# A change to a kernel

A Trainium2 kernel in Tile for eight cores. Each change is traced through the code before it is run; then its result is given, and at the end why.

## The inputs

From the reference program:

~~~python
D_MODEL = 1024
BATCH = 1
SEQ = 512
DEPTH = 2
HEAD_DIM = 64
N_HEADS = D_MODEL // HEAD_DIM
A_GROUPS = ((128, 1), (512, 4), (2048, 16))
A_HEADS_PER_GROUP = N_HEADS // 4
A_HEADS = A_HEADS_PER_GROUP * len(A_GROUPS)
B_HEADS = N_HEADS - A_HEADS
GRID_W = 64
NA_ROWS_MAX = 8
NA_COLS = 16
NA_QCOLS = 16
T5_BUCKETS = 32
T5_MAX_DIST = 1024
CONV_WIDTH = 31
N_EXPERTS = 16
N_GROUPS = 4
TOP_K = 2
D_EXPERT = 512
ALPHA = (2 * DEPTH) ** 0.25
BETA = (8 * DEPTH) ** -0.25
LN_EPS = 1e-5
NEG = -1e30
kernel_name = "hybrid_dilated_natten_conformer_moe_encoder"
_drawn_inputs = setup_float32
def setup_float32(seed: int = 0) -> dict:
    key = jax.random.key(0)
    ks = jax.random.split(key, 24)
    f32 = jnp.float32
    d = D_MODEL
    n_even = (DEPTH + 1) // 2
    n_odd = DEPTH // 2
    def nrm(k, shape, scale):
        return jax.random.normal(k, shape, f32) * scale
    return {
        'x': nrm(ks[0], (BATCH, SEQ, d), 1.0),
        'w_in_attn': nrm(ks[1], (n_even, d, 3 * d), d ** -0.5),
        'w_out_attn': nrm(ks[2], (n_even, d, d), d ** -0.5 * BETA),
        'rel_bias': nrm(ks[3], (T5_BUCKETS, A_HEADS), 0.2),
        'rpb_2d': nrm(ks[4], (n_even, B_HEADS, 2 * NA_ROWS_MAX - 1, 2 * NA_COLS - 1), 0.2),
        'w_pw1': nrm(ks[5], (n_odd, d, 2 * d), d ** -0.5),
        'b_pw1': nrm(ks[6], (n_odd, 2 * d), 0.02),
        'w_dw': nrm(ks[7], (n_odd, CONV_WIDTH, d), CONV_WIDTH ** -0.5),
        'b_dw': nrm(ks[8], (n_odd, d), 0.02),
        'conv_ln_g': 1.0 + nrm(ks[9], (n_odd, d), 0.05),
        'conv_ln_b': nrm(ks[10], (n_odd, d), 0.02),
        'w_pw2': nrm(ks[11], (n_odd, d, d), d ** -0.5 * BETA),
        'b_pw2': nrm(ks[12], (n_odd, d), 0.02),
        'ln_mix_g': 1.0 + nrm(ks[13], (DEPTH, d), 0.05),
        'ln_mix_b': nrm(ks[14], (DEPTH, d), 0.02),
        'ln_ffn_g': 1.0 + nrm(ks[15], (DEPTH, d), 0.05),
        'ln_ffn_b': nrm(ks[16], (DEPTH, d), 0.02),
        'w_router': nrm(ks[17], (d, N_EXPERTS), d ** -0.5),
        'router_bias': nrm(ks[18], (N_EXPERTS,), 0.01),
        'w_gate': nrm(ks[19], (DEPTH, N_EXPERTS, d, D_EXPERT), d ** -0.5),
        'w_up': nrm(ks[20], (DEPTH, N_EXPERTS, d, D_EXPERT), d ** -0.5),
        'w_down': nrm(ks[21], (DEPTH, N_EXPERTS, D_EXPERT, d), D_EXPERT ** -0.5 * BETA),
    }
def setup_float32(seed=0):
    import zlib
    import numpy as np
    out = dict(_drawn_inputs(seed))
    spreads = {}
    factors = {'rel_bias': 3.398,
     'rpb_2d': 3.16,
     'b_pw1': 8.0,
     'b_dw': 3.338,
     'conv_ln_b': 3.807,
     'b_pw2': 3.007,
     'conv_ln_g': 2.758}
    for name, (base, spread) in spreads.items():
        noise = np.random.default_rng([zlib.crc32(name.encode()), seed]).standard_normal(out[name].shape)
        drawn = base * np.exp(spread * noise) if base else spread * noise
        out[name] = __import__('jax').numpy.asarray(drawn.astype(out[name].dtype))
    for name, factor in factors.items():
        out[name] = (out[name] * factor).astype(out[name].dtype)
    return out
def setup_inputs():
    return {k: jnp.asarray(v).astype(jnp.bfloat16) for k, v in setup_float32(0).items()}
~~~

## The kernel

This version passes the check below. Parts that the changes do not touch are left out, as marked.

~~~python
import math
from contextlib import ExitStack
import ml_dtypes
import numpy as np
import concourse.bass as bass
from concourse import mybir
BF = mybir.dt.bfloat16
F32 = mybir.dt.float32
# ... lines 9 to 15 stand in the diff
GROUP = [list(range(8))]
S, D, H = 512, 1024, 512
ALPHA = 4 ** 0.25
EPS = 1e-5
NEG = -1e30
CAP = 128
TAPS = 31
SIDE_BANKS = ("warm", "tvp", "pwt", "rsump", "lnp", "pos", "cnt", "pgs", "pmean", "pR", "pvar", "lgt")
def input_shard_spec():
    e = ("core_a", "core_b", "hbm")
    return {
        "w_gate": (None, e, None, None),
        "w_up": (None, e, None, None),
# ... lines 29 to 32 left out
def _bucket_onehot():
    rel = np.arange(1024) - 511
    n = np.abs(rel)
    nf = np.maximum(n, 1).astype(np.float32)
    large = 8 + (np.log(nf / np.float32(8)) / np.float32(math.log(1024 / 8)) * np.float32(8)).astype(np.int32)
    large = np.minimum(large, 15)
    b = np.where(rel > 0, 16, 0) + np.where(n < 8, n, large)
    return (np.arange(32)[:, None] == b[None, :]).astype(np.float32)
def _masks():
    d = np.arange(896)[None, :] + np.arange(128)[:, None] - 511
    out = []
    for dil in (1, 4, 16):
        out.append((d % dil == 0) & (np.abs(d) <= 64 * dil))
    w0 = np.clip((127 - np.arange(128)) % 64 - 8, 0, 48)[:, None]
    k = np.arange(896)[None, :] % 64
    out.append((k >= w0) & (k < w0 + 16))
    return np.where(np.stack(out), 0.0, NEG)
def kernel(tc, ins, outs):
    with tc.manual_schedule():
        with ExitStack() as es:
            _kernel(tc, ins, outs, es)
def _kernel(tc, ins, outs, es):
    nc = tc.nc
    bf16 = ml_dtypes.bfloat16
    PE, DV, AC, PL = nc.tensor, nc.vector, nc.scalar, nc.gpsimd
    idx = np.arange(128)
    eye = np.eye(128, dtype=np.float32)
    anti = eye[::-1]
    ahi = float(np.float32(ALPHA).astype(bf16))
    alo = float(np.float32(ALPHA - ahi).astype(bf16))
# ... lines 63 to 69 stand in the diff
                            pairm * np.where(idx < 64, 1.0, -1.0)[:, None]], 1).astype(np.float32)
    cf_d = nc.inline_tensor(np.ascontiguousarray(cf_np), name="c_f32")
    onehot_d = nc.inline_tensor(_bucket_onehot().astype(bf16), name="c_onehot")
    masks_d = nc.inline_tensor(_masks().astype(bf16), name="c_masks")
    pid = nc.sync.partition_id()
    vpid = nc.vector.partition_id()
    snap = nc.sync.snap
    wp = es.enter_context(tc.sbuf_pool(name="wp", bufs=1))
    sp = es.enter_context(tc.sbuf_pool(name="sp", bufs=1))
    ap2 = es.enter_context(tc.sbuf_pool(name="ap2", bufs=3))
# ... lines 80 to 82 left out
    dma = nc.sync.dma_start
    spilling = []
    def ps(name, dt=F32):
        shape = [128, 512] if dt == F32 else [128, 1024]
        if spilling or name.startswith(SIDE_BANKS):
            return pq.tile(shape, dt, name=name, tag="s")
        return pp.tile(shape, dt, name=name, tag="b")
    def after(ins_, *on):
        for o in on:
            tc.add_manual_dep(ins_.ins, o.ins.name, mybir.DependencyInfo(mybir.DependencyClass.Sync, mybir.DependencyReason.DATA), reason="load order")
    class Exchange:
        def __init__(self, *bufs):
            self.cm = tc.collective(replica_groups=GROUP, shared_outs=list(bufs), sems=len(bufs))
            self.cc = self.cm.__enter__()
            self.bufs, self.n = bufs, 0
        def send(self, in_ap, out_ap=None, **kw):
            sem, full = self.cc.sems[self.n], self.bufs[self.n]
            self.n += 1
            inc = self.cc.remote_dma_broadcast_einops(full if out_ap is None else out_ap, in_ap, remote_sem=sem, **kw)
            self.cc.wait_inc(sem, inc, acquire=[full])
            if self.n == len(self.bufs):
                self.cm.__exit__(None, None, None)
# ... lines 105 to 114 stand in the diff
    warm_in = wp.tile([128, 512], BF, name="warm_in")
    DV.memset(warm_in[:], 0.0)
    DV.memset(relb[:], 0.0)
    def warm(n):
        p = ps(f"warm{len(warmed)}")
        warmed.append(n)
        for _ in range(n):
            PE.matmul(p[:], warm_in[:, 0:128], warm_in[:], start=True, stop=True)
# ... lines 123 to 140 stand in the diff
    offs = (pid * 128 + isb * 1536, pid * 128 + isb * 1024 + 768, pid * 128 + isb * 512 + 1536)
    wi = ins["w_in_attn"]
    def load_win(n):
# ... lines 144 to 156 stand in the diff
    trans_x(1)
    for i in range(2):
        p = ps(f"tvp{i}")
        PE.matmul(p[0:16, :], relb[:], oneh[:, i * 512:i * 512 + 512], start=True, stop=True)
        DV.tensor_copy(tvs[:, i * 512:i * 512 + 512], p[0:16, :])
    dma(tv[0:12, :], tvs[0:12, :])
    trans_x(2)
    trans_x(3)
    load_win(1)
    mask = T([128, 896], "mask", BF, "P")
    dma(mask[:], masks_d[bass.ds(snap(pid // 2), 1), :, :].rearrange("o p k -> (o p) k"))
    bw = T([128, 2, 896], "bw", BF, "ysend")
    for hh in range(2):
        row = tv[bass.ds(snap(pid * 2 + hh), 1), :]
        src = bass.AP(row.tensor, row.offset, [[1, 128], [1, 896]])
        dma(bw[:, hh, :], src)
    dma(cf[:], cf_d[:])
    wdw = wp.tile([32, 128], BF, name="wdw")
    DV.memset(wdw[:], 0.0)
    dma(wdw[0:TAPS, :], ins["w_dw"][0, :, :])
    x_own = sp.tile([128, 512], BF, name="x_own")
    xo = x[0, :, :].rearrange("(t s a) (h c) -> s h t a c", t=4, s=8, h=2)
    for h in range(2):
        dma(x_own[h * 64:h * 64 + 64, :], xo[bass.ds(pid, 1), h, :, :, :].rearrange("o t a c -> (o t) a c"))
    wout = wp.tile([128, 8, D], BF, name="wout", tag="w16")
    wov = ins["w_out_attn"][0, :, :].rearrange("(k p) d -> p k d", p=128)
    for i in range(4):
        dma(wout[:, 2 * i:2 * i + 2, :], wov[:, 2 * i:2 * i + 2, :])
    def bc_half(ap1d, name, tag=None):
        t = wp.tile([128, 512], BF, name=name, tag=tag or name)
        for h in range(2):
            dma(t[h * 64:h * 64 + 64, :], ap1d[:, h * 512:h * 512 + 512].broadcast_to([64, 512]))
        return t
    lng, lnb = [None] * 4, [None] * 4
    def load_ln(i):
        key = "ln_ffn" if i % 2 else "ln_mix"
        lng[i] = bc_half(ins[key + "_g"][i // 2:i // 2 + 1, :], f"lg{i}", f"lg{i % 2}")
        lnb[i] = bc_half(ins[key + "_b"][i // 2:i // 2 + 1, :], f"lb{i}", f"lb{i % 2}")
    load_ln(0)
    wr = wp.tile([128, 8, 16], BF, name="wr")
    dma(wr[:], ins["w_router"][:, :].rearrange("(k p) e -> p k e", p=128))
    lcol = wp.tile([128, 2, 2, 8], BF, name="lcol")
    for l in range(2):
        for i, key in enumerate(("ln_mix_g", "ln_mix_b")):
            dma(lcol[:, l, i, :], ins[key][l, :].rearrange("(r c) -> c r", c=128))
    rbias = wp.tile([64, 16], BF, name="rbias")
    dma(rbias[:], ins["router_bias"][:].rearrange("(o e) -> o e", o=1).broadcast_to([64, 16]))
    W = {}
    def moe_tile(l, key):
        kk, n = (4, 1024) if key == "w_down" else (8, 512)
        W[key, l] = wp.tile([128, 2, kk, n], BF, name=f"{key}{l}", tag=f"{key}{l}")
    def load_moe(l, key, e, part, gate=()):
        t = W[key, l]
        kk = t.shape[2] // 2
        ks = slice(part * kk, part * kk + kk)
        d_ = dma(t[:, e, ks, :], ins[key][l, e, :, :].rearrange("(k p) n -> p k n", p=128)[:, ks, :])
        after(d_, *gate)
    for key in ("w_gate", "w_up", "w_down"):
        moe_tile(0, key)
    for part in range(2):
        load_moe(0, "w_gate", 0, part)
    def vproj(t):
        p = ps(f"v{t}")
# ... lines 220 to 224 left out
    for c0, c1 in ((384, 896), (0, 384)):
        DV.tensor_tensor(bw[:, :, c0:c1], bw[:, :, c0:c1], mask[:, c0:c1].unsqueeze(1).broadcast_to([128, 2, c1 - c0]), op=A.add)
    qT = sp.tile([128, S], BF, name="qT")
    kT = sp.tile([128, S], BF, name="kT")
    for n, dst in ((0, qT), (1, kT)):
        p = ps(f"qk{n}")
        for k in range(8):
            PE.matmul(p[:], win[:, k, n, :], xT[:, k, :], start=(k == 0), stop=(k == 7))
        if n == 0:
            AC.mul(dst[:], p[:], 0.125)
        else:
            AC.copy(dst[:], p[:])
    warm(3)
    pw = ps("pwt", BF)
# ... lines 239 to 249 stand in the diff
    prs, poss = {}, {}
    last_exp = {}
    def att_s(i):
        t, hh = divmod(i, 2)
        st = osend[:, t, 128:136].bitcast(F32)
        p = ps(f"s{i}")
        hs = slice(hh * 64, hh * 64 + 64)
        PE.matmul(p[:], anti_, bw[:, hh, 384 - 128 * t:896 - 128 * t], start=True, stop=False)
        PE.matmul(p[:], qT[hs, t * 128:t * 128 + 128], kT[hs, :], start=False, stop=True)
        nm = st[:, 2 + hh:3 + hh]
        DV.tensor_reduce(nm, p[:], axis=AX.X, op=A.max, negate=True)
        pr = ap2.tile([128, 512], BF, name="pr")
        last_exp[i] = AC.activation(pr[:], p[:], F.Exp, bias=nm, scale=1.0)
        prs[i] = pr
    def att_t(i):
        pT = ps(f"pT{i}", BF)
        for kt in range(4):
            PE.transpose(pT[:, kt * 128:kt * 128 + 128], prs[i][:, kt * 128:kt * 128 + 128], ident)
        pts = ap2.tile([128, 4, 128], BF, name="pts")
        (DV.tensor_copy if i % 2 else AC.copy)(pts[:], pT[:, 0:512].rearrange("p (k q) -> p k q", k=4))
        prs[i] = pts
    def att_o(i):
        t, hh = divmod(i, 2)
        if hh == 0:
            poss[t] = ps(f"o{t}")
# ... lines 275 to 288 left out
    ex.send(osend[:].bitcast(U32), rearrange="R (S a) t f -> S (t a) R f", sizes={"a": 16})
    wrg = wp.tile([128, 2, 8, 16], F32, name="wrg")
    rsum = wp.tile([64, 2, 2, 16], F32, name="rsum")
    prs_ = ps("rsump")
    warm(8)
    for l in range(2):
        PL.tensor_tensor(wrg[:, l], wr[:], lcol[:, l, 0, :].unsqueeze(2).broadcast_to([128, 8, 16]), op=A.mult)
        for i in range(2):
            c0 = (2 * l + i) * 16
            for k in range(8):
                PE.matmul(prs_[0:64, c0:c0 + 16], lcol[:, l, i, k:k + 1].broadcast_to([128, 64]), wr[:, k, :], start=(k == 0), stop=(k == 7))
# ... lines 300 to 310 left out
    AC.activation(ee[:], ee[:], F.Exp)
    es_ = sp.tile([64, 3, 2, 2], F32, name="es_")
    DV.tensor_tensor(es_[:], ee[:], sv, op=A.mult)
    den = sp.tile([64, 2, 2], F32, name="den")
    DV.tensor_reduce(den[:].rearrange("p r h -> p (r h)"), es_[:].rearrange("p g r h -> p (r h) g"), axis=AX.X, op=A.add)
    DV.reciprocal(den[:], den[:])
    DV.tensor_tensor(wt[:, 0:12].rearrange("p (g r) -> p g r", g=3), ee[:].rearrange("p g r h -> p g (r h)"),
                     den[:].rearrange("p r h -> p (r h)").unsqueeze(1).broadcast_to([64, 3, 4]), op=A.mult)
# ... lines 319 to 322 left out
    pT = ps("oTp", BF)
    mproj = [ps(f"mproj{q}")[:, 0:256] for q in range(2)]
# ... lines 325 to 327 left out
    warm(6)
    for i in range(2):
        rs = slice(4 * i, 4 * i + 4)
        DV.tensor_tensor(oc[:, 8 * i:8 * i + 8, :].rearrange("p (r h) c -> p r h c", h=2), ov[:, rs],
                         wv_[:, rs].unsqueeze(3).broadcast_to([64, 4, 2, 64]), op=A.mult)
        for r in range(4 * i, 4 * i + 4):
            PE.transpose(pT[:, r * 64:r * 64 + 64], oc[:, 2 * r:2 * r + 2, :].rearrange("p h c -> p (h c)"), ident[0:64, 0:64])
        AC.copy(oT[:, rs, :], pT[:, 256 * i:256 * i + 256].rearrange("p (r c) -> p r c", r=4))
    AC.copy(rsum[:].rearrange("p l i e -> p (l i e)"), prs_[0:64, 0:64])
    for l in range(2):
        DV.tensor_scalar(rsum[:, l, 0, :], rsum[:, l, 0, :], -1.0, None, op0=A.mult)
    def col_pair(out_t, lhs, rhs, q, stop):
        for h in range(2):
            c0 = h * 512 + q * 256
            PE.matmul(out_t[h * 64:h * 64 + 64, :], lhs, rhs[:, c0:c0 + 256], start=False, stop=stop)
    for q in range(2):
        for r in range(8):
            col_pair(mproj[q], oT[:, r, :], wout[:, r, :], q, r == 7)
# ... lines 346 to 355 stand in the diff
    def ln_eps(i):
        p = ps(f"lnp{i}")
        PE.matmul(p[:, 0:3], pairm_, epsf[:, 0:3], start=True, stop=False)
        return p
    def ln_rstd(p, mv, i):
        PE.matmul(p[:, 0:2], pairm_, mv[:], start=False, stop=False)
        PE.matmul(p[:, 2:3], difm_, mv[:, 0:1], start=False, stop=True)
        ve = T([128, 2], f"ve{i}")
        rstd = T([128, 1], f"rstd{i}")
        DV.tensor_copy(ve[:], p[:, 1:3])
        DV.scalar_tensor_tensor(ve[:, 0:1], ve[:, 1:2], ve[:, 1:2], ve[:, 0:1], op0=A.mult, op1=A.add)
        PL.tensor_tensor(rstd[:], ve[:, 0:1], nhalf[:, 0:1], op=A.pow)
        mean = T([128, 1], f"mean{i}")
        DV.tensor_copy(mean[:], p[:, 0:1])
        return mean, rstd
    def ln_center(y, mean, i):
        z = T([128, 512], f"z{i}", F32, "lz")
        for q in range(2):
# ... lines 374 to 381 stand in the diff
            AC.copy(yc[:, q * 256:q * 256 + 256], y[q])
        mv = ln_stats(y, i)
        pl = ln_eps(i)
        p = ps(f"ycT{l}")
        for j in range(4):
            PE.transpose(p[:, j * 128:j * 128 + 128], yc[:, j * 128:j * 128 + 128], eyef)
        ycT = T([128, 4, 2, 64], f"ycT{l}", F32, "xf")
        for q in range(2):
            AC.copy(ycT[:, 2 * q:2 * q + 2], p[:, q * 256:q * 256 + 256].rearrange("p (j h c) -> p j h c", j=2, h=2))
        mean, rstd = ln_rstd(pl, mv, i)
        lg = ps(f"lgt{l}")
        for j in range(4):
            for h in range(2):
                PE.matmul(lg[0:64, 0:16], ycT[:, j, h, :], wrg[:, l, h * 4 + j, :], start=(j == 0 and h == 0), stop=(j == 3 and h == 1))
        warm(9)
        z = ln_center(y, mean, i)
        tl = T([64, 16], f"tl{l}")
        DV.scalar_tensor_tensor(tl[:], rsum[:, l, 0, :], mean[0:64, :], lg[0:64, 0:16], op0=A.mult, op1=A.add)
# ... lines 400 to 407 stand in the diff
        sel = T([64, 16], f"sel{l}")
        DV.tensor_tensor(sel[:], sc[:], rbias[:], op=A.add)
        s4 = sel[:].rearrange("p (g a b) -> p g a b", g=4, a=2)
        pr6 = T([64, 4, 6], f"pr6{l}")
        DV.tensor_tensor(pr6[:, :, 0:4].rearrange("p g (b c) -> p g b c", b=2), s4[:, :, 0, :].unsqueeze(3).broadcast_to([64, 4, 2, 2]),
                         s4[:, :, 1, :].unsqueeze(2).broadcast_to([64, 4, 2, 2]), op=A.add)
        DV.tensor_tensor(pr6[:, :, 4:6], s4[:, :, :, 0], s4[:, :, :, 1], op=A.add)
        grp = T([64, 4], f"grp{l}")
        gm = T([64, 1], f"gm{l}")
        DV.tensor_reduce(gm[:], pr6[:], axis=AX.XY, op=A.max)
        DV.tensor_reduce(grp[:], pr6[:], axis=AX.X, op=A.max)
        pen = T([64, 4], f"pen{l}")
        DV.tensor_scalar(pen[:], grp[:], gm[:], -1e30, op0=A.is_lt, op1=A.mult)
        v = T([64, 16], f"v_{l}")
        DV.tensor_tensor(v[:].rearrange("p (g a) -> p g a", g=4), sel[:].rearrange("p (g a) -> p g a", g=4),
                         pen[:].unsqueeze(2).broadcast_to([64, 4, 4]), op=A.add)
        m8 = T([64, 8], f"m8{l}")
# ... lines 425 to 432 stand in the diff
        PE.matmul(p, ahi_, hi, start=True, stop=False)
        PE.matmul(p, alo_, hi, start=False, stop=False)
        PE.matmul(p, ahi_, lo, start=False, stop=False)
    def spill(l, count, posf, g2, xg, ysend, base=CAP):
        with tc.If(count > base, name=f"spill{l}_{base}"):
            u = f"{l}_{base}"
            spilling.append(base)
            DV.tensor_scalar(posf[:], posf[:], 1024.0 - base if base == CAP else -float(CAP), None, op0=A.add)
            P = T([128, 8, 2, CAP], f"P{u}", BF, "P")
            for r in range(8):
                DV.tensor_tensor(P[:, r], iota_.unsqueeze(1).broadcast_to([128, 2, CAP]),
                                 posf[:, r].unsqueeze(2).broadcast_to([128, 2, CAP]), op=A.is_equal)
            xe = T([128, 2, 4, 2, CAP], f"xe{u}", BF, "xe")
            for j in range(4):
                for h in range(2):
# ... lines 448 to 471 stand in the diff
                    DV.tensor_tensor(dst, scatter(PT, yd, q, r, u), dst, op=A.add)
# ... lines 473 to 478 stand in the diff
        for dst, w in ((pg, W["w_gate", l]), (pu, W["w_up", l])):
            for m in range(4):
                for k in range(8):
                    PE.matmul(dst[:, m * CAP:m * CAP + CAP], w[:, e, k, m * 128:m * 128 + 128],
                              xe[:, k // 4, k % 4, e, :], start=(k == 0), stop=(k == 7))
        th = T([128, n], f"th{u}{e}", F32, "f2")
        AC.activation(th[:], pg[:, 0:n], F.Tanh, scale=0.5)
        DV.scalar_tensor_tensor(th[:], th[:], 1.0, pg[:, 0:n], op0=A.add, op1=A.mult)
# ... lines 487 to 502 stand in the diff
            for e in range(2):
                for h in range(2):
                    PE.matmul(py[h * 64:h * 64 + 64, rr * 256:rr * 256 + 256], PT[0:CAP, e, r + rr, :],
                              yd[0:CAP, e, h * 512 + q * 256:h * 512 + q * 256 + 256], start=(e == 0), stop=(e == 1))
        return py[:].rearrange("p (r c) -> p r c", r=2)
    def moe(hi, lo, l, xg, gall, hooks):
        yr = [T([128, 8, 256], f"yr{l}{q}", BF, f"yr{q}") for q in range(2)]
        exy = Exchange(yr[0][:], yr[1][:])
        g2 = T([64, 8, 2], f"g2{l}", BF)
        mk = T([64, 8, 2], f"mk{l}", BF)
        gsel = gall[:, :, bass.ds(vpid * 2, 2)]
        got = DV.tensor_scalar(mk[:], gsel, 0.0, None, op0=A.is_gt)
        hooks["routed"](got)
        pos = ps(f"pos{l}")
        PE.matmul(pos[:, 0:16], trim[0:64, :], mk[:].rearrange("p r e -> p (r e)"), start=True, stop=False)
        for r in range(7):
            n = 7 - r
            PE.matmul(pos[:, 2 * r + 2:16].rearrange("p (r e) -> p r e", e=2), ones[0:64, :], mk[:, r:r + 1, :].broadcast_to([64, n, 2]),
                      start=False, stop=(r == 6))
        wsr = T([64, 8], f"wsr{l}")
        DV.reciprocal(wsr[:], gall[:, :, 16])
        DV.scalar_tensor_tensor(g2[:], gsel, 0.5, wsr[:].unsqueeze(2).broadcast_to([64, 8, 2]), op0=A.mult, op1=A.mult)
        posb = T([128, 8, 2], f"posb{l}", BF)
        DV.tensor_scalar(posb[:], pos[:, 0:16].rearrange("p (r e) -> p r e", e=2), 1024.0, None, op0=A.add)
        pcnt = ps(f"cnt{l}")
# ... lines 528 to 536 stand in the diff
        DV.tensor_reduce(most[:], pcnt[0:1, 0:2], axis=AX.X, op=A.max)
        xe = T([128, 2, 4, 2, CAP], f"xe{l}", BF, "xe")
        for j in range(4):
            pa = [ps(f"ga{l}{j}{h}") for h in range(2)]
# ... lines 541 to 568 stand in the diff
                (DV.tensor_copy if (r // 2) % 2 else AC.copy)(ysend[:, q, r:r + 2, :], scatter(PT, yd, q, r, l))
        count = nc.values_load(most[0:1, 0:1], engines=ENGINES, min_val=0, max_val=S)
        y = [ps(f"yacc{l}{q}")[:, 0:256] for q in range(2)]
        for q in range(2):
            c = slice(q * 256, q * 256 + 256)
            residual(y[q], hi[:, c], lo[:, c])
        warm(6)
        spill(l, count, posf, g2, xg, ysend)
        for q in range(2):
            exy.send(ysend[:, q], rearrange="R p S f -> S p R f")
        for q in range(2):
            for r in range(8):
                PE.matmul(y[q], ident, yr[q][:, r, :], start=False, stop=(r == 7))
# ... lines 582 to 591 stand in the diff
    bdw = wp.tile([128, 1], BF, name="bdw")
    cgb = wp.tile([128, 2, 8], BF, name="cgb")
    late = {}
    def load_conv():
        for n in range(2):
            o = snap(pid * 128 + n * 1024)
            dma(wpw1[:, :, n, :], ins["w_pw1"][0, :, bass.ds(o, 128)].rearrange("(k p) c -> p k c", p=128))
            dma(bpw1[:, n:n + 1], ins["b_pw1"][0, bass.ds(o, 128)].rearrange("(c o) -> c o", o=1))
        dma(bdw[:], ins["b_dw"][0, :].rearrange("(c o) -> c o", o=1))
        dma(cgb[:, 0, :], ins["conv_ln_g"][0, :].rearrange("(r c) -> c r", c=128))
        dma(cgb[:, 1, :], ins["conv_ln_b"][0, :].rearrange("(r c) -> c r", c=128))
        late["bpw2"] = bc_half(ins["b_pw2"][0:1, :], "bpw2")
    def load_pw2():
        t = wp.tile([128, 8, D], BF, name="wpw2", tag="w16")
        v = ins["w_pw2"][0, :, :].rearrange("(k p) d -> p k d", p=128)
        for i in range(4):
            dma(t[:, 2 * i:2 * i + 2, :], v[:, 2 * i:2 * i + 2, :])
        late["wpw2"] = t
    def routed0(got):
        for part in range(2):
            load_moe(0, "w_up", 1, part, (got,))
        for e in range(2):
            for part in range(2):
                load_moe(0, "w_down", e, part)
        load_ln(1)
        load_conv()
# ... lines 618 to 647 stand in the diff
    bp = T([128, 3], "bp")
    DV.tensor_copy(bp[:, 0:1], bpw1[:, 0:1])
    DV.tensor_scalar(bp[:, 1:2], bpw1[:, 1:2], 0.5, None, op0=A.mult)
    DV.tensor_copy(bp[:, 2:3], bdw[:])
    up = T([128, 544], "up", BF, "osend")
    DV.memset(up[:], 0.0)
    cr = T([128, 8, 64], "cr", BF, "vx")
# ... lines 655 to 666 stand in the diff
    sg = T([128, 512], "sg", F32, "f2")
# ... lines 668 to 679 stand in the diff
    cv = T([128, 8, 64], "cv", BF, "sq")
    th = T([128, 8, 64], "cth", F32, "yr0")
    for i in range(2):
        AC.activation(sq[:, 4 * i:4 * i + 4], cr[:, 4 * i:4 * i + 4], F.Square)
    pm = ps("pmean")
    pmr = ps("pmeanr")
    for r in range(8):
        PE.matmul(pm[0:64, 0:1], cr[:, r, :], ones[:, 0:1], start=(r == 0), stop=(r == 7))
    for r in range(8):
        PE.matmul(pmr[:, 0:64], ones, cr[:, r, :], start=(r == 0), stop=(r == 7))
    pv = ps("pvar")
    for r in range(8):
        PE.matmul(pv[0:64, 0:1], sq[:, r, :], onef[:, 0:1], start=(r == 0), stop=(r == 7))
    warm(3)
    ms = T([64, 4], "ms")
    mean = T([128, 64], "cmean")
    DV.tensor_scalar(ms[:, 0:1], pm[0:64, 0:1], -1.0 / 1024, None, op0=A.mult)
    DV.tensor_scalar(mean[:], pmr[:, 0:64], -1.0 / 1024, None, op0=A.mult)
    DV.tensor_scalar(ms[:, 1:2], ms[:, 0:1], ms[:, 0:1], -1.0, op0=A.mult, op1=A.mult)
    for i in range(2):
        q = slice(4 * i, 4 * i + 4)
        DV.tensor_tensor(xcg[:, q], cr[:, q], mean[:].unsqueeze(1).broadcast_to([128, 4, 64]), op=A.add)
    DV.tensor_scalar(ms[:, 1:2], ms[:, 1:2], EPS, None, op0=A.add)
    DV.scalar_tensor_tensor(ms[:, 2:3], pv[0:64, 0:1], 1.0 / 1024, ms[:, 1:2], op0=A.mult, op1=A.add)
    PL.tensor_tensor(ms[:, 3:4], ms[:, 2:3], nhalf[0:64, 0:1], op=A.pow)
    DV.tensor_tensor(xcg[:], xcg[:], cgb[:, 0, :].unsqueeze(2).broadcast_to([128, 8, 64]), op=A.mult)
    dg = T([64, 64], "dg")
    DV.tensor_scalar(dg[:], eyef[0:64, 0:64], ms[:, 3:4], None, op0=A.mult)
    pR = ps("pR")
    PE.matmul(pR[:, 0:64], onef[0:64, :], dg[:], start=True, stop=True)
    for i in range(2):
        q = slice(4 * i, 4 * i + 4)
        DV.tensor_tensor(xcg[:, q], xcg[:, q], pR[:, 0:64].unsqueeze(1).broadcast_to([128, 4, 64]), op=A.mult)
        DV.tensor_tensor(xcg[:, q], xcg[:, q], cgb[:, 1, q].unsqueeze(2).broadcast_to([128, 4, 64]), op=A.add)
        AC.activation(th[:, q], xcg[:, q], F.Tanh)
    for i in range(2):
        q = slice(4 * i, 4 * i + 4)
        DV.scalar_tensor_tensor(cv[:, q], th[:, q], 1.0, xcg[:, q], op0=A.add, op1=A.mult)
    pc2 = [ps(f"pc2{q}")[:, 0:256] for q in range(2)]
    for q in range(2):
        c = slice(q * 256, q * 256 + 256)
        residual(pc2[q], hi2[:, c], lo2[:, c])
        PE.matmul(pc2[q], ident, late["bpw2"][:, c], start=False, stop=False)
    for rr in range(2):
        for q in range(2):
            for r in range(4 * rr, 4 * rr + 4):
# ... lines 726 to 747 stand in the diff
~~~

## The check

Each version is built for the chip and then run in the instruction-level simulator with its race detector on. The run must end, and the outputs must be finite and agree with the reference within bounds. A version can fail by a data race, a semaphore race, a deadlock, NaN or inf, wrong values, a read of memory that it has not written, or a refusal by the build. The simulator fills memory that was never written with NaN and refuses most reads of bytes that still belong to an earlier tile. Tile gives a tile its slot at its first write; tiles of one tag take their slots in the order in which the code first writes them, while other ready work may be reordered; a deadlock over slots is found when the kernel is built. The race detector takes semaphore waits and drains, with what follows from them, as order. Queue order serves between TensorE's matmuls and transposes, except in the row-tile case below; on another engine it does not order a compute instruction's write after an earlier compute instruction's read, whatever the distance. It also counts as data races, when nothing orders them, two engines on one PSUM bank and 32-partition quadrant, reads included; two matmuls from different row tiles of one tiling mode into one bank and quadrant; and two Pool instructions in which different Q7 cores both read or both write the same 16 partitions, the cores being counted from each operand's start partition. A wait on an engine's compute instruction covers its earlier compute instructions. Most reads of SBUF or PSUM bytes last written under another tensor's name are refused, padding included.

## Change 1, to the kernel above

~~~diff
--- before.py
+++ after.py
@@ -9,7 +9,7 @@
 U32 = mybir.dt.uint32
 I32 = mybir.dt.int32
 E_ = mybir.EngineType
-ENGINES = (E_.PE, E_.DVE, E_.Activation)
+ENGINES = (E_.PE, E_.DVE, E_.Activation, E_.Pool)
 A = mybir.AluOpType
 F = mybir.ActivationFunctionType
 AX = mybir.AxisListType
@@ -63,7 +63,8 @@
     dup = (idx[None, :] % 64 == np.arange(128)[:, None]).astype(np.float32)
     tri = (np.arange(128)[:, None] < (idx[None, :] % 64)).astype(np.float32) - 1024.0 * dup
     iota = np.tile(np.arange(CAP, dtype=np.float32)[None, :], (128, 1))
-    cb_np = np.concatenate([eye, anti, ahi * eye, alo * eye, tri, np.ones((128, 128), np.float32), iota], 1)
+    cb_np = np.concatenate([eye, anti, ahi * eye, alo * eye, tri, np.ones((128, 128), np.float32), iota,
+                            (idx[:, None] % 32 + 96 == np.arange(224)[None, :]).astype(np.float32)], 1)
     cb_d = nc.inline_tensor(cb_np.astype(bf16), name="c_bf")
     pairm = 0.5 * ((idx[:, None] % 64) == (idx[None, :] % 64)).astype(np.float32)
     cf_np = np.concatenate([pairm, eye, np.ones((128, 128)), np.full((128, 16), -0.5), np.tile([[0.0, EPS, 0.0, 0.0]], (128, 4)),
@@ -105,10 +106,11 @@
     def T(shape, name, dt=F32, tag=None):
         return sp.tile(shape, dt, name=name, **({"tag": tag} if tag else {}))
     x = ins["x"]
-    cb = wp.tile([128, 768 + CAP], BF, name="cb")
+    cb = wp.tile([128, 992 + CAP], BF, name="cb")
     cf = wp.tile([128, 544], F32, name="cf")
     ident, anti_, ahi_, alo_, trim, ones = (cb[:, i * 128:i * 128 + 128] for i in range(6))
     iota_ = cb[:, 768:768 + CAP]
+    fold_ = cb[:, 768 + CAP:992 + CAP]
     pairm_, eyef, onef, nhalf, epsf = cf[:, 0:128], cf[:, 128:256], cf[:, 256:384], cf[:, 384:400], cf[:, 400:416]
     difm_ = cf[:, 416:544]
     relb = wp.tile([32, 16], BF, name="relb")
@@ -123,18 +125,17 @@
     warmed = []
     oneh = T([32, 1024], "oneh", BF, "xe")
     tv = dp.tile([16, 1024], BF, name="tv")
-    xt_tok = T([128, 4, D], "xt_tok", BF, "xg")
+    xt_tok = [T([128, 2, D], f"xt_tok{i}", BF, f"xg{i}") for i in range(2)]
     xv = x[0, :, :].rearrange("(t p) d -> p t d", p=128)
-    dma(xt_tok[:, 0, :], xv[:, 0, :])
+    dma(xt_tok[0][:, 0, :], xv[:, 0, :])
     dma(cb[:, 0:128], cb_d[:, 0:128])
-    dma(xt_tok[:, 1, :], xv[:, 1, :])
+    dma(xt_tok[0][:, 1, :], xv[:, 1, :])
     dma(relb[:, 0:12], ins["rel_bias"][:, :])
     dma(oneh[:], onehot_d[:])
     for t in range(2, 4):
-        dma(xt_tok[:, t, :], xv[:, t, :])
+        dma(xt_tok[1][:, t - 2, :], xv[:, t, :])
     dma(tv[12:16, :].rearrange("h (a b) -> (h a) b", b=128), warm_in[0:32, 0:128])
     dma(cb[:, 128:], cb_d[:, 128:])
-    dma(tv[12:16, 48:48 + 960].rearrange("h (i s) -> h i s", s=64)[:, :, 0:31], ins["rpb_2d"][0, :, :, :])
     tvs = T([16, 1024], "tvs", BF, "yd")
     win = wp.tile([128, 8, 3, 128], BF, name="win", tag="win")
     isb = snap((pid + 2) // 8)
@@ -144,13 +145,14 @@
         dma(win[:, :, n, :], wi[0, :, bass.ds(snap(offs[n]), 128)].rearrange("(k p) c -> p k c", p=128))
     load_win(2)
     load_win(0)
+    dma(tv[12:16, 48:48 + 960].rearrange("h (i s) -> h i s", s=64)[:, :, 0:31], ins["rpb_2d"][0, :, :, :])
     xT = wp.tile([128, 8, S], BF, name="xT", tag="w_down1")
     vx = sp.tile([128, 4, 2, 65], BF, name="vx")
     DV.memset(vx[:], 1.0)
     def trans_x(t):
         p = ps(f"xTp{t}", BF)
         for k in range(8):
-            PE.transpose(p[:, k * 128:k * 128 + 128], xt_tok[:, t, k * 128:k * 128 + 128], ident)
+            PE.transpose(p[:, k * 128:k * 128 + 128], xt_tok[t // 2][:, t % 2, k * 128:k * 128 + 128], ident)
         (DV.tensor_copy if t % 2 else AC.copy)(xT[:, :, t * 128:t * 128 + 128], p[:].rearrange("p (k c) -> p k c", k=8))
     warm(4)
     trans_x(0)
@@ -239,11 +241,9 @@
     PE.transpose(pw[:, 0:32], wdw[:], ident[0:32, 0:32])
     wdt = sp.tile([128, 32], BF, name="wdt")
     DV.tensor_copy(wdt[:], pw[:, 0:32])
-    diag = wp.tile([128, TAPS, 128], BF, name="diag")
-    for k in range(0, TAPS, 4):
-        n = min(4, TAPS - k)
-        PL.tensor_tensor(diag[:, k:k + n, :], ident.unsqueeze(1).broadcast_to([128, n, 128]),
-                         wdt[:, k:k + n].unsqueeze(2).broadcast_to([128, n, 128]), op=A.mult)
+    diag = wp.tile([128, TAPS, 32], BF, name="diag")
+    PL.tensor_tensor(diag[:], fold_[:, 96:128].unsqueeze(1).broadcast_to([128, TAPS, 32]),
+                     wdt[:, 0:TAPS].unsqueeze(2).broadcast_to([128, TAPS, 32]), op=A.mult)
     osend = sp.tile([128, 4, 136], BF, name="osend")
     orecv = T([64, 8, 136], "orecv", BF)
     ex = Exchange(orecv[:].bitcast(U32))
@@ -346,10 +346,11 @@
     for key, e in (("w_up", 0), ("w_gate", 1)):
         for part in range(2):
             load_moe(0, key, e, part, (comb0,))
+    st_last = []
     def ln_stats(y, i):
         st = T([128, 2, 6], f"bs{i}")
         for q in range(2):
-            DV.bn_stats(st[:, q, :], y[q])
+            st_last[:] = [DV.bn_stats(st[:, q, :], y[q])]
         mv = T([128, 2], f"mv{i}")
         DV.bn_aggr(mv[:], st[:].rearrange("p j s -> p (j s)"))
         return mv
@@ -374,8 +375,9 @@
             c = slice(q * 256, q * 256 + 256)
             DV.scalar_tensor_tensor(z[:, c], y[q], mean[:], lng[i][:, c], op0=A.subtract, op1=A.mult)
         return z
-    def ln_out(out, z, rstd, i):
-        return DV.scalar_tensor_tensor(out, z[:], rstd[:], lnb[i][:], op0=A.mult, op1=A.add)
+    def ln_out(out, z, rstd, i, q):
+        c = slice(q * 256, q * 256 + 256)
+        return DV.scalar_tensor_tensor(out[:, c], z[:, c], rstd[:], lnb[i][:, c], op0=A.mult, op1=A.add)
     def norm_route(y, i, l, hi, lo, gates, exg):
         yc = T([128, 512], f"yc{l}", F32, "f2")
         for q in range(2):
@@ -400,8 +402,8 @@
         DV.scalar_tensor_tensor(tl[:], tl[:], rstd[0:64, :], rsum[:, l, 1, :], op0=A.mult, op1=A.add)
         ex_ = T([64, 16], f"ex{l}")
         AC.activation(ex_[:], tl[:], F.Exp, scale=-1.0)
-        last = ln_out(hi[:], z, rstd, i)
-        exg.send(hi[:], repeat="R p f -> S p R f")
+        ln_out(hi, z, rstd, i, 0)
+        exg.send(hi[:, 0:256], repeat="R p f -> S p R f")
         sc = T([64, 16], f"sc{l}")
         DV.tensor_scalar(sc[:], ex_[:], 1.0, None, op0=A.add)
         DV.reciprocal(sc[:], sc[:])
@@ -425,8 +427,11 @@
         DV.max(m8[:], v[:])
         DV.scalar_tensor_tensor(gates[:, 0:16], v[:], m8[:, 1:2], sc[:], op0=A.is_ge, op1=A.mult, accum_out=gates[:, 16:17])
         exg.send(gates[:], repeat="R p f -> S p R f")
+        last = ln_out(hi, z, rstd, i, 1)
+        exg.send(hi[:, 256:512], repeat="R p f -> S p R f")
         xf = T([128, 512], f"xf{l}", F32, "xf")
-        ln_out(xf[:], z, rstd, i)
+        for q in range(2):
+            ln_out(xf, z, rstd, i, q)
         DV.tensor_tensor(lo[:], xf[:], hi[:], op=A.subtract)
         return last
     def residual(p, hi, lo):
@@ -448,24 +453,19 @@
                     pa = ps(f"ga{u}{j}{h}")
                     hs = slice(h * 64, h * 64 + 64)
                     for r in range(8):
-                        PE.matmul(pa[:, 0:2 * CAP], xg[hs, r, j * 128:j * 128 + 128],
+                        PE.matmul(pa[:, 0:2 * CAP], xg[j // 2][hs, r, j % 2 * 128:j % 2 * 128 + 128],
                                   P[hs, r, :, :].rearrange("p e c -> p (e c)"), start=(r == 0), stop=(r == 7))
                     AC.copy(xe[:, h, j, :, :], pa[:, 0:2 * CAP].rearrange("p (e c) -> p e c", e=2))
-            pgs = ps(f"pgs{u}")
-            for e in range(2):
-                for r in range(8):
-                    PE.matmul(pgs[0:CAP, e:e + 1], P[0:64, r, e, :], g2[:, r, e:e + 1], start=(r == 0), stop=(r == 7))
-            gs = T([128, 2], f"gs{u}")
-            DV.tensor_copy(gs[0:CAP, :], pgs[0:CAP, 0:2])
+            Pg = gated(P, g2, u)
             PT = T([128, 2, 8, 64], f"PT{u}", BF, "PT")
             yd = T([128, 2, D], f"yd{u}", BF, "yd")
             for e in range(2):
                 ppt = ps(f"ppt{u}{e}", BF)
                 for r in range(8):
-                    PE.transpose(ppt[0:CAP, r * 64:r * 64 + 64], P[0:64, r, e, :], ident[0:64, 0:64])
+                    PE.transpose(ppt[0:CAP, r * 64:r * 64 + 64], Pg[:, r, e, :], ident[0:64, 0:64])
                 AC.copy(PT[0:CAP, e, :, :], ppt[0:CAP, 0:512].rearrange("p (r c) -> p r c", r=8))
                 hid = gate_up(l, e, xe, u)
-                down(l, e, hid, gs, yd, u)
+                down(l, e, hid, yd, u)
             for q in range(2):
                 for r in range(0, 8, 2):
                     dst = ysend[:, q, r:r + 2, :]
@@ -473,6 +473,12 @@
             spilling.pop()
             if base + CAP < S:
                 spill(l, count, posf, g2, xg, ysend, base + CAP)
+    def gated(P, g2, u):
+        Pg = T([64, 8, 2, CAP], f"Pg{u}", BF, "Pg")
+        for r in range(0, 8, 2):
+            PL.tensor_tensor(Pg[:, r:r + 2].rearrange("p r e c -> p (r e) c"), P[0:64, r:r + 2].rearrange("p r e c -> p (r e) c"),
+                             g2[:, r:r + 2].rearrange("p r e -> p (r e)").unsqueeze(2).broadcast_to([64, 4, CAP]), op=A.mult)
+        return Pg
     def gate_up(l, e, xe, u):
         n = 4 * CAP
         pg, pu = ps(f"pg{u}{e}"), ps(f"pu{u}{e}")
@@ -487,16 +493,13 @@
         hid = T([128, 4, CAP], f"hid{u}{e}", BF, f"hid{e}")
         DV.tensor_tensor(hid[:], th[:].rearrange("p (m c) -> p m c", m=4), pu[:, 0:n].rearrange("p (m c) -> p m c", m=4), op=A.mult)
         return hid
-    def down(l, e, hid, gs, yd, u):
+    def down(l, e, hid, yd, u):
         for half in range(2):
             py = ps(f"py{u}{e}{half}")
             for m in range(4):
                 PE.matmul(py[0:CAP, :], hid[:, m, :], W["w_down", l][:, e, m, half * 512:half * 512 + 512], start=(m == 0), stop=(m == 3))
             dst = yd[0:CAP, e, half * 512:half * 512 + 512]
-            if half:
-                DV.tensor_scalar(dst, py[0:CAP, :], gs[0:CAP, e:e + 1], None, op0=A.mult)
-            else:
-                AC.activation(dst, py[0:CAP, :], F.Copy, scale=gs[0:CAP, e:e + 1])
+            (DV.tensor_copy if half else AC.copy)(dst, py[0:CAP, :])
     def scatter(PT, yd, q, r, u):
         py = ps(f"ys{u}{q}{r}")
         for rr in range(2):
@@ -528,9 +531,10 @@
         for r in range(8):
             PE.matmul(pcnt[0:1, 0:2], ones[0:64, 0:1], mk[:, r, :], start=(r == 0), stop=(r == 7))
         P = T([128, 8, 2, CAP], f"P{l}", BF, "P")
-        for r in range(0, 8, 2):
-            DV.tensor_tensor(P[:, r:r + 2].rearrange("p r e c -> p (r e) c"), iota_.unsqueeze(1).broadcast_to([128, 4, CAP]),
+        for r in (6, 0, 2, 4):
+            (PL if r == 6 else DV).tensor_tensor(P[:, r:r + 2].rearrange("p r e c -> p (r e) c"), iota_.unsqueeze(1).broadcast_to([128, 4, CAP]),
                              posb[:, r:r + 2].rearrange("p r e -> p (r e)").unsqueeze(2).broadcast_to([128, 4, CAP]), op=A.is_equal)
+        Pg = gated(P, g2, l)
         posf = T([128, 8, 2], f"posf{l}")
         DV.tensor_copy(posf[:], pos[:, 0:16].rearrange("p (r e) -> p r e", e=2))
         most = T([1, 1], f"most{l}", I32)
@@ -541,28 +545,22 @@
             for r in range(8):
                 for h in range(2):
                     hs = slice(h * 64, h * 64 + 64)
-                    PE.matmul(pa[h][:, 0:2 * CAP], xg[hs, r, j * 128:j * 128 + 128],
+                    PE.matmul(pa[h][:, 0:2 * CAP], xg[j // 2][hs, r, j % 2 * 128:j % 2 * 128 + 128],
                               P[hs, r, :, :].rearrange("p e c -> p (e c)"), start=(r == 0), stop=(r == 7))
             for h in range(2):
                 (DV.tensor_copy if h else AC.copy)(xe[:, h, j, :, :], pa[h][:, 0:2 * CAP].rearrange("p (e c) -> p e c", e=2))
         hid = [gate_up(l, 0, xe, l)]
-        pgs = ps(f"pgs{l}")
-        for e in range(2):
-            for r in range(8):
-                PE.matmul(pgs[0:CAP, e:e + 1], P[0:64, r, e, :], g2[:, r, e:e + 1], start=(r == 0), stop=(r == 7))
-        gs = T([128, 2], f"gs{l}")
-        DV.tensor_copy(gs[0:CAP, :], pgs[0:CAP, 0:2])
         PT = T([128, 2, 8, 64], f"PT{l}", BF, "PT")
         ppt = ps(f"ppt{l}", BF)
         for e in range(2):
             for r in range(8):
-                PE.transpose(ppt[0:CAP, e * 512 + r * 64:e * 512 + r * 64 + 64], P[0:64, r, e, :], ident[0:64, 0:64])
+                PE.transpose(ppt[0:CAP, e * 512 + r * 64:e * 512 + r * 64 + 64], Pg[:, r, e, :], ident[0:64, 0:64])
             AC.copy(PT[0:CAP, e, :, :], ppt[0:CAP, e * 512:e * 512 + 512].rearrange("p (r c) -> p r c", r=8))
         hid.append(gate_up(l, 1, xe, l))
         hooks["ffn"]()
         yd = T([128, 2, D], f"yd{l}", BF, "yd")
         for e in range(2):
-            down(l, e, hid[e], gs, yd, l)
+            down(l, e, hid[e], yd, l)
         ysend = T([128, 2, 8, 256], f"ysend{l}", BF, "ysend")
         for q in range(2):
             for r in range(0, 8, 2):
@@ -582,10 +580,10 @@
         return y
     hi1 = sp.tile([128, 512], BF, name="hi1", tag="hi")
     lo1 = sp.tile([128, 512], BF, name="lo1", tag="lo")
-    xg = T([128, 8, 512], "xg0", BF, "xg")
+    xg = [T([128, 8, 256], f"xg0{q}", BF, f"xg{q}") for q in range(2)]
     gall = T([64, 8, 17], "gall0")
     gates = T([64, 17], "gates0")
-    exg = Exchange(xg[:], gall[:])
+    exg = Exchange(xg[0][:], gall[:], xg[1][:])
     norm_route(mproj, 0, 0, hi1, lo1, gates, exg)
     wpw1 = wp.tile([128, 8, 2, 128], BF, name="wpw1", tag="win")
     bpw1 = wp.tile([128, 2], BF, name="bpw1")
@@ -618,30 +616,35 @@
         load_pw2()
         for key in ("w_gate", "w_up", "w_down"):
             moe_tile(1, key)
-        for key in ("w_gate", "w_up"):
-            for e in range(2):
-                for part in range(2):
-                    load_moe(1, key, e, part)
+        for e in range(2):
+            for part in range(2):
+                load_moe(1, "w_gate", e, part)
     nop = lambda *a: None
     p = moe(hi1, lo1, 0, xg, gall, {"routed": routed0, "ffn": nop})
     hi2 = sp.tile([128, 512], BF, name="hi2", tag="hi2")
     xf2 = sp.tile([128, 512], F32, name="xf2", tag="xf")
-    cx = T([128, 8, 512], "cx", BF, "xg")
-    exc = Exchange(cx[:])
+    cx = [T([128, 8, 256], f"cx{q}", BF, f"xg{q}") for q in range(2)]
+    exc = Exchange(cx[0][:], cx[1][:])
     mv = ln_stats(p, 1)
+    for e in range(2):
+        for part in range(2):
+            load_moe(1, "w_up", e, part, (st_last[0],))
     pl = ln_eps(1)
     mean, rstd = ln_rstd(pl, mv, 1)
     warm(5)
     z = ln_center(p, mean, 1)
-    ln_out(hi2[:], z, rstd, 1)
-    ln_out(xf2[:], z, rstd, 1)
-    pT2 = ps("x2Tp", BF)
-    for j in range(4):
-        PE.transpose(pT2[:, j * 128:j * 128 + 128], hi2[:, j * 128:j * 128 + 128], ident)
     x2T = T([128, 512], "x2T", BF, "kT")
-    AC.copy(x2T[:], pT2[:, 0:512])
-    exc.send(x2T[:], repeat="R p f -> S p R f")
-    warm(9)
+    for q in range(2):
+        ln_out(hi2, z, rstd, 1, q)
+        pT2 = ps(f"x2Tp{q}", BF)
+        for j in range(2):
+            c = q * 256 + j * 128
+            PE.transpose(pT2[:, j * 128:j * 128 + 128], hi2[:, c:c + 128], ident)
+        AC.copy(x2T[:, q * 256:q * 256 + 256], pT2[:, 0:256])
+        exc.send(x2T[:, q * 256:q * 256 + 256], repeat="R p f -> S p R f")
+    warm(8)
+    for q in range(2):
+        ln_out(xf2, z, rstd, 1, q)
     lo2 = sp.tile([128, 512], BF, name="lo2", tag="lo")
     DV.tensor_tensor(lo2[:], xf2[:], hi2[:], op=A.subtract)
     DV.tensor_scalar(cgb[:], cgb[:], 0.5, None, op0=A.mult)
@@ -655,12 +658,13 @@
     load_ln(2)
     load_ln(3)
     exr = Exchange(cr[:])
-    cxv = cx[:].rearrange("p r (j h t a) -> p j h t r a", j=4, h=2, t=4)
+    cxv = [cx[q][:].rearrange("p r (j h t a) -> p j h t r a", j=2, h=2, t=4) for q in range(2)]
     pc = [ps("pca"), ps("pcg")]
-    for n in (1, 0):
-        for j in range(4):
-            for h in range(2):
-                first = PE.matmul(pc[n][:], wpw1[:, h * 4 + j, n, :], cxv[:, j, h], start=(j == 0 and h == 0), stop=(j == 3 and h == 1))
+    for q in range(2):
+        for n in (1, 0):
+            for j in range(2):
+                for h in range(2):
+                    first = PE.matmul(pc[n][:], wpw1[:, h * 4 + 2 * q + j, n, :], cxv[q][:, j, h], start=(q == j == h == 0), stop=(q == j == h == 1))
     for e in range(2):
         for part in range(2):
             load_moe(1, "w_down", e, part, (first,))
@@ -668,12 +672,22 @@
     AC.activation(sg[:], pc[1][:], F.Tanh, scale=0.5, bias=bp[:, 1:2])
     DV.tensor_scalar(sg[:], sg[:], 0.5, 0.5, op0=A.mult, op1=A.add)
     DV.scalar_tensor_tensor(up[:, 15:527], pc[0][:], bp[:, 0:1], sg[:], op0=A.add, op1=A.mult)
-    pcv = ps("pcv")
-    for k in range(TAPS):
-        PE.matmul(pcv[:], diag[:, k, :], up[:, k:k + 512], start=(k == 0), stop=(k == TAPS - 1))
-    warm(6)
+    pcv = [ps(f"pcv{r}") for r in range(4)]
+    for k0 in range(0, TAPS, 4):
+        for r in range(4):
+            for c in range(min(4, TAPS - k0)):
+                k, rows = k0 + c, slice(32 * r, 32 * r + 32)
+                PE.matmul(pcv[r][32 * c:32 * c + 32, :], diag[rows, k, :], up[rows, k:k + 512],
+                          start=(k0 == 0), stop=(k + 4 >= TAPS), tile_position=(32 * r, 32 * c))
+    part = T([128, 4, 512], "part", BF, "P")
+    for r in range(4):
+        (DV.tensor_copy if r % 2 else AC.copy)(part[:, r, :], pcv[r][:])
+    pcs = ps("pcs")
+    for r in range(4):
+        PE.matmul(pcs[:], fold_[:, 96 - 32 * r:224 - 32 * r], part[:, r, :], start=(r == 0), stop=(r == 3))
+    warm(5)
     cs = T([128, 8, 64], "cs", BF, "qT")
-    AC.activation(cs[:].rearrange("p s (t a) -> p t s a", t=4), pcv[:].rearrange("p (t s a) -> p t s a", t=4, s=8), F.Identity, bias=bp[:, 2:3])
+    AC.activation(cs[:].rearrange("p s (t a) -> p t s a", t=4), pcs[:].rearrange("p (t s a) -> p t s a", t=4, s=8), F.Identity, bias=bp[:, 2:3])
     exr.send(cs[:], rearrange="R c S p -> S c R p")
     sq = T([128, 8, 64], "sq", F32, "lz")
     xcg = T([128, 8, 64], "xcg", F32, "f2")
@@ -726,22 +740,23 @@
                 col_pair(pc2[q], cv[:, r, :], late["wpw2"][:, r, :], q, r == 7)
     hi3 = sp.tile([128, 512], BF, name="hi3", tag="hi")
     lo3 = sp.tile([128, 512], BF, name="lo3", tag="lo")
-    xg3 = T([128, 8, 512], "xg1", BF, "xg")
+    xg3 = [T([128, 8, 256], f"xg1{q}", BF, f"xg{q}") for q in range(2)]
     gall3 = T([64, 8, 17], "gall1")
     gates3 = T([64, 17], "gates1")
-    exg3 = Exchange(xg3[:], gall3[:])
+    exg3 = Exchange(xg3[0][:], gall3[:], xg3[1][:])
     norm_route(pc2, 2, 1, hi3, lo3, gates3, exg3)
     p = moe(hi3, lo3, 1, xg3, gall3, {"routed": nop, "ffn": nop})
     x4 = sp.tile([128, 512], BF, name="x4", tag="hi2")
-    xo4 = T([128, 8, 512], "xo4", BF, "xg")
-    exo = Exchange(xo4[:])
+    xo4 = [T([128, 8, 256], f"xo4{q}", BF, f"xg{q}") for q in range(2)]
+    exo = Exchange(xo4[0][:], xo4[1][:])
     mv = ln_stats(p, 3)
     pl = ln_eps(3)
     mean, rstd = ln_rstd(pl, mv, 3)
     z = ln_center(p, mean, 3)
-    ln_out(x4[:], z, rstd, 3)
-    exo.send(x4[:], repeat="R p f -> S p R f")
-    od = outs[0][0, :, :].rearrange("(t r a) (h c) -> h t a r c", t=4, r=8, h=2)
-    for h in range(2):
-        for t in range(4):
-            (nc.sync if t % 2 else nc.scalar).dma_start(od[h, t], xo4[h * 64 + t * 16:h * 64 + t * 16 + 16, :, :])
+    od = outs[0][0, :, :].rearrange("(t r a) (h q c) -> h q t a r c", t=4, r=8, h=2, q=2)
+    for q in range(2):
+        ln_out(x4, z, rstd, 3, q)
+        exo.send(x4[:, q * 256:q * 256 + 256], repeat="R p f -> S p R f")
+    for q in range(2):
+        for h in range(2):
+            (nc.scalar if h else nc.sync).dma_start(od[h, q], xo4[q][h * 64:h * 64 + 64, :, :])
~~~

### Trace

1. Hunks in order.
- `ENGINES` gains Pool, so `count` is also loaded there.
- `cb` grows to 992+CAP columns, with `fold_`.
- `xt_tok` splits into two tiles, tags `xg0`/`xg1`. The `rpb_2d` DMA moves later.
- `diag` shrinks to [128, 31, 32] in one Pool instruction.
- `ln_stats` records its last `bn_stats`. `ln_out` works by column half.
- `norm_route` sends hi half 0, gates, hi half 1.
- `gated` builds `Pg` (new tag) on Pool. `gs`/`pgs` go, and `down` only copies.
- P's r=6 block moves to Pool.
- `xg`, `cx`, `xg3` and `xo4` split in two. The `w_up` layer-1 loads move behind `bn_stats`.
- The pointwise matmul loops over q.
- The depthwise convolution becomes 32×32 tiles into four `pcv` banks, then `part` (tag `P`), then `pcs`.
- The output DMAs drop the loop over t.

2. Constants. The columns are 6·128 + 128 + 224 = 1120 = 992 + 128, equal to `cb`. `fold_ = cb[:, 768 + CAP:992 + CAP]` is columns 896..1119. Its entry is 1 where p%32+96 == j. Columns 96:128 give p%32 == c, so `diag[p,k,c]` holds `wdt[p,k]` on c = p%32. The existing `dma(cb[:, 128:], cb_d[:, 128:])` writes all of it under `cb`.

3. Space. `diag` goes from 7936 to 1984 B, `cb` gains 448 and `Pg` adds 8·2·128·2 = 4096. The net is −1408 B before the small `gs` tiles. `part` is 4·512·2 = 4096 B, the same as P. Each `xg` half is 4096 B, and so is each `xt_tok` half (2·1024·2). Space closes.

4. Is the moved `rpb_2d` DMA still after the zero fill and before use? The zero fill of `tv[12:16]` comes first in code, and the `bw` reads through `row` come after `load_win(1)`. The DMA sits between them, on the same `tv` tile. It closes.

5. Exchange pairing. `Exchange(xg[0][:], gall[:], xg[1][:])` indexes buffers by `self.n`. `norm_route` sends `hi[:, 0:256]` (n=0), `gates` (n=1), `hi[:, 256:512]` (n=2), and leaves the context at n=3. The sems are three, one per buffer. Could the second `ln_out` change bytes that the first send is reading? It writes columns 256..511 only, which are disjoint. `exc` and `exo` make two sends with q=0,1 in buffer order. The old occupants of tags `xg0`/`xg1` are last read by the transposes, the gather matmuls (spill included) or the pointwise matmuls, all earlier in code than the next tenant's sends.

6. Gather indices. `xg[j // 2][hs, r, j % 2 * 128:...]`: j=0 is half 0 columns 0..127, j=1 is 128..255, j=3 is half 1 columns 128..255. They match old columns j·128.

7. `gated`. For r=0,2,4,6 it multiplies P[0:64] by `g2`, with operands at partition 0, all SBUF, so GpSimd's lack of a PSUM port does not matter. `g2` is written before `posb`, hence before `gated`. Do Q7 cores cross partitions between the P write and the Pg read? Both start at partition 0, so each core keeps its own 16. Blocks 0, 2 and 4 come from DVE, and Tile supplies that wait. The DVE blocks do not read Pool's output, so no cycle arises. Inside `tc.If` Pool now executes instructions; `values_load(... engines=ENGINES` supplies Pool's register.

8. Are values kept? P is 0/1 and `g2` is bf16, so `Pg` is exact. `PT` is now the gated transpose, and `yd` is the ungated result in bf16. Scatter multiplies them with fp32 accumulation, which is the old product with the rounding in another place. Each transpose reads [64,128] and writes [128,64] bf16, an even run. The removed `gs` has no reader left: both `down` calls lose the argument.

9. `st_last[:] = [...]` mutates a list, so the closure needs no rebinding. `load_moe(1, "w_up", ..., (st_last[0],))` follows `ln_stats(p, 1)`. The `W["w_up", 1]` tile was made in an earlier hook. `bn_stats` depends on yacc, not on these loads, so the SP queue's wait is satisfiable.

10. Pointwise loop. `x2T` column j·128 + token for j=2q+jj goes into `cx[q]`. The weight index `h * 4 + 2 * q + j` agrees: q=1, j=1, h=1 gives 7. `q == j == h == 0` is true once per n, and `== 1` once at its last trip. The two groups have separate banks, so interleaving them clears nothing. Half 1 of `x2T` is copied while half 0 is sent, on disjoint columns.

11. Depthwise tiles. k0=0: r=0..3, c=0..3, `rows` 32r..32r+31, output `pcv[r][32c:32c+32]`, position (32r, 32c), equal to the operands' start partitions. k0=12: k=12..15, neither start nor stop. k0=28: c=0..2, k=28..30, all stop; for c=3 the last is k=27, and 31>=31 stops it. Does `first_mm` for one c clear another c's sums? The Trainium skill's PSUM page makes the zero region bank × written quadrant, and each c owns a quadrant. Do row tiles share a bank? `pcv = [ps(f"pcv{r}") for r in range(4)]` gives each r its own. Every quadrant gets written, so the `part` copies read written data.

12. Fold. For r, column m of `fold_[:, 96-32r:224-32r]` is 1 where m = p%32 + 32r. It sums the four column partials of channel m. The slices run from 96:224 (r=0) to 0:128 (r=3), inside 224. `part` rounds to bf16 before an fp32 sum, a small error. `up[rows, k:k+512]` ends at 542 of 544.

13. PSUM slots. Four `pcv` tiles live together in tag `b`. `pca`/`pcg` are read by `sg`/`up` before the first tap can run. The pool's `bufs` line is left out, so the count is not confirmed. `pcs` waits at most for `pca`/`pcg` or an earlier tile, all read without needing `pcs`.

14. Tag `P`: P0, its spill tiles, then `part`, then P1. Each next tenant's first write depends only on earlier reads. `part` is read by the four `pcs` matmuls, well before P1.

15. Output DMA. `od[h, q]` is [4, 16, 8, 256] (t, a, r, c) and the source is [64, 8, 256]. Is the rank mismatch refused? `x_own[h * 64:h * 64 + 64, :]` already takes a [4, 16, 512] source into [64, 512], so with equal counts a rank mismatch alone is not refused. Element order agrees: partition h·64+t·16+a, then r, then c. The destination cannot merge t with a (131072 against 16·1024 elements), so it keeps four dims, where the printed plain DMAs use at most three. The Trainium skill does not say whether a plain DMA has a dim limit, so this stays a build risk. Columns h·512+q·256+c match the halves.

16. Weighing. No certain fault has appeared. The riskiest new accesses are the row-tiled writes, closed by one `pcv` tile per r. What remains are the four-dim output DMA and the unprinted bank count. The forecast is a pass.

Verdict before the run: it passes the check (chance of passing: 69 in 100).

### Result

The version was refused by the build.

~~~text
AssertionError: tensor_tensor on nc.gpsimd: is_equal with in0 dt.bfloat16, in1 dt.bfloat16 and out dt.bfloat16 has no Pool-engine datapath: with a floating-point out the Pool engine runs only pow, or add, subtract and mult on floating-point inputs (neuron-cc: NCC_IBIR766 "the Pool engine only supports pow/add/subtract/mult for float TensorTensor", or NCC_IXCG966 / NCC_IXCG083 when in0 is a 32- or 64-bit integer); use nc.vector.tensor_tensor
~~~

## Trying a fix

The build refuses a `tensor_tensor` on `nc.gpsimd` with op `is_equal`, bfloat16 inputs and a bfloat16 output: with a floating-point output the Pool engine runs only pow, add, subtract and mult. The change's line `(PL if r == 6 else DV).tensor_tensor(P[:, r:r + 2]...` in `moe` brings it about. Its loop `for r in (6, 0, 2, 4):` takes r = 6 first and hands Pool the comparison of `iota_` (in0, from the BF tile `cb`) with `posb` (in1, BF) into `P` (out, BF). Before the change DV ran all four blocks. A repair can put this comparison on an engine that has it, and the message names `nc.vector.tensor_tensor`. The other printed Pool calls use mult or pow: `diag`, `gated`, `wrg`, `rstd` and `ms`. The spill's `is_equal` already runs on DV, so one line needs mending.

~~~diff
--- before.py
+++ after.py
@@ -533,5 +533,5 @@
         P = T([128, 8, 2, CAP], f"P{l}", BF, "P")
         for r in (6, 0, 2, 4):
-            (PL if r == 6 else DV).tensor_tensor(P[:, r:r + 2].rearrange("p r e c -> p (r e) c"), iota_.unsqueeze(1).broadcast_to([128, 4, CAP]),
+            DV.tensor_tensor(P[:, r:r + 2].rearrange("p r e c -> p (r e) c"), iota_.unsqueeze(1).broadcast_to([128, 4, CAP]),
                              posb[:, r:r + 2].rearrange("p r e -> p (r e)").unsqueeze(2).broadcast_to([128, 4, CAP]), op=A.is_equal)
         Pg = gated(P, g2, l)
~~~

All four blocks of `P` now come from DV, as in the passing kernel, and `gated` on Pool keeps its mult, an op the message allows. The patch adds no tile and no wait cycle. The refusal came while layer 0's `moe` was being built, so later lines are untried: the row-tiled matmuls with `tile_position`, the unprinted bank count behind four `pcv` tiles, and the four-dim output DMA. Those leave a moderate risk. Chance of passing: 66 in 100.

The patched version was refused by the build.

~~~text
ValueError: Unable to balance aps with more than 3 dims for APs out and xo40_4250 with shapes [4, 16, 8, 256] and [64, 8, 1, 256]; aps [[131072, 4], [1024, 16], [16384, 8], [1, 256]] and [[2048, 64], [256, 8], [1, 1], [1, 256]]
Generated at kernel.py:762
ant_traceback:   File "test.py", line 546, in test_kernel
_ret = kernel(tc, ins, outs)
File "kernel.py", line 53, in kernel
_kernel(tc, ins, outs, es)
File "kernel.py", line 762, in _kernel
(nc.scalar if h else nc.sync).dma_start(od[h, q], xo4[q][h * 64:h * 64 + 64, :, :])
[cut]
~~~

### A second try, on top of the first

The run shows the first fault gone: the build passes the comparison in `moe` and stops at kernel.py:762, the output DMA, a second fault that the first one hid. The message is cut after that line. It cannot balance access patterns of more than three dims: the out side is [4, 16, 8, 256] with steps 131072, 1024, 16384 and 1, and `xo40_4250` is [64, 8, 1, 256]. The change set this off by dropping the loop over t, so `od[h, q]` keeps t, a, r and c. One step of t is 128·1024 = 131072 elements, but 16 steps of a cover 16384, so t and a do not merge. A repair has to lower the rank to three. Indexing t again, as the old lines did, is the direct way; step 15 named this risk. `x_own` has three dims and built.

~~~diff
--- before.py
+++ after.py
@@ -760,3 +760,4 @@
     for q in range(2):
         for h in range(2):
-            (nc.scalar if h else nc.sync).dma_start(od[h, q], xo4[q][h * 64:h * 64 + 64, :, :])
+            for t in range(4):
+                (nc.sync if t % 2 else nc.scalar).dma_start(od[h, q, t], xo4[q][h * 64 + t * 16:h * 64 + t * 16 + 16, :, :])
~~~

`od[h, q, t]` is [16, 8, 256] and the source is 16 partitions of [8, 256], so both sides have three dims in one order, and 2·2·4 = 16 DMAs cover the output once. No tile is added. Line 762 is the kernel's last statement, so emission should end. Slot deadlock, races and values are still untried, with the row-tiled convolution and the unprinted bank count as the main risks. Chance of passing: 77 in 100.

The patched version passed the check.

The run confirms that no further refusal, race or wrong value follows once `P` is compared on DVE and the output is stored per `t`; the patched version was not run on a chip. Both patches cure their faults. They give up Pool's share of building `P` and the single store per `h` and `q`. The order `(6, 0, 2, 4)` stays, now without its Pool trip. No other printed place needs mending.

## Why change 1 failed

The deciding rule comes from the build: not every operation that DVE takes has a Pool form. Before the change DVE ran the whole comparison, which protected these lines; the Pool multiplication in `gated` is an accepted form.

The second rule is also the build's: a plain DMA whose access patterns cannot be balanced in three dims is refused. Indexing `t` in the old output loop had kept the destination at three.

On a chip. The build refuses this version, so no program exists and nothing reaches a chip.

The trace in hindsight. Step 7 went wrong. Step 1 had noted "P's r=6 block moves to Pool", but step 7 tested its partitions, waits and Q7 cores and never its operation. Its remark "all SBUF, so GpSimd's lack of a PSUM port does not matter" concerns the multiplication in `gated`. Whether an operation accepted on DVE is also accepted on Pool was never asked. In the printed code before the change, Pool tensor-tensor instructions use only `A.mult` and `A.pow`, while the same comparison stood on `DV`; that pattern should have raised the question.

Step 15 held: it found that t and a cannot merge, and called the four-dim output DMA a build risk. The second run turned that risk into a refusal. Step 16 still weighed the row-tiled writes as the riskiest accesses, and its "No certain fault has appeared" was wrong: two faults stood in the code, of which it listed only the output DMA, as a risk that remained. The row-tiled convolution passed the check in the patched version, and so did the bank count, which step 16 left open.

Step 14's list of tenants leaves out `mask`, the first tile of tag `P`. Its last reads, the additions into `bw`, come before the first P, so nothing turns on it.

To carry over. When a change moves a tensor-tensor instruction from DVE to Pool, check its operation together with the operand dtypes: with a floating-point output the build accepts only pow, or add, subtract and mult on floating-point inputs, so a bf16 `is_equal` is refused. When a change merges DMAs by dropping a loop, count the dims that remain after merging on each side: a plain DMA that needs more than three is refused.
